# A change to a kernel

A Trainium2 kernel in Tile. Each change is traced through the code before it is run; then its result is given, and at the end why.

## The inputs

From the reference program:

~~~python
D_MODEL = 2048
BATCH = 1
SEQ = 256
DEPTH = 1
CHUNK = 64
Q_BLOCK = 128
ROPE_THETA = 10000.0
NORM_EPS = 1e-6
N_HEADS = 16
N_KV_HEADS = 4
HEAD_DIM = 128
ATTN_WIDTH = N_HEADS * HEAD_DIM
KV_WIDTH = N_KV_HEADS * HEAD_DIM
TOPK_MAX = 256
N_IDX_HEADS = 16
IDX_DIM = 64
SSM_EXPAND = 2
SSM_WIDTH = SSM_EXPAND * D_MODEL
SSM_HEAD_DIM = 64
SSM_HEADS = SSM_WIDTH // SSM_HEAD_DIM
SSM_GROUPS = 8
SSM_STATE = 128
CONV_WIDTH = 4
CONV_CH = SSM_WIDTH + 2 * SSM_GROUPS * SSM_STATE
D_FF = -(-8 * D_MODEL // (3 * 256)) * 256
IN_SIZES = (ATTN_WIDTH, KV_WIDTH, KV_WIDTH, N_IDX_HEADS * IDX_DIM, IDX_DIM, N_IDX_HEADS, SSM_WIDTH, CONV_CH, SSM_HEADS)
IN_COLS = sum(IN_SIZES)
kernel_name = 'hybrid_dsa_ssd_block'
_drawn_inputs = setup_inputs
def setup_inputs(seed: int = 0) -> dict:
    key = jax.random.key(seed)
    ks = jax.random.split(key, 20)
    f32 = jnp.float32
    L = DEPTH
    def nrm(k, shape, fan_in):
        return jax.random.normal(k, shape, f32) * (fan_in ** -0.5)
    def gain(k, shape):
        return 1.0 + 0.02 * jax.random.normal(k, shape, f32)
    dt0 = jnp.exp(jax.random.uniform(ks[8], (L, SSM_HEADS), f32, minval=math.log(1e-3), maxval=math.log(1e-1)))
    return {
        'x': jax.random.normal(ks[0], (BATCH, SEQ, D_MODEL), f32),
        'w_in': nrm(ks[1], (L, D_MODEL, IN_COLS), D_MODEL),
        'w_gate': nrm(ks[2], (L, D_MODEL, 2 * D_MODEL), D_MODEL),
        'w_attn_branch': nrm(ks[3], (L, ATTN_WIDTH, D_MODEL), ATTN_WIDTH),
        'w_ssm_branch': nrm(ks[4], (L, SSM_WIDTH, D_MODEL), SSM_WIDTH),
        'w_out': nrm(ks[5], (L, D_MODEL, D_MODEL), D_MODEL),
        'conv_w': nrm(ks[6], (L, CONV_WIDTH, CONV_CH), CONV_WIDTH),
        'conv_b': 0.02 * jax.random.normal(ks[7], (L, CONV_CH), f32),
        'dt_bias': dt0 + jnp.log(-jnp.expm1(-dt0)),
        'a_log': jnp.log(jax.random.uniform(ks[9], (L, SSM_HEADS), f32, minval=1.0, maxval=16.0)),
        'd_skip': 1.0 + 0.1 * jax.random.normal(ks[10], (L, SSM_HEADS), f32),
        'g_ssm_norm': gain(ks[11], (L, SSM_WIDTH)),
        'g_mix': gain(ks[12], (L, D_MODEL)),
        'g_ffn': gain(ks[13], (L, D_MODEL)),
        'w_ffn_in': nrm(ks[14], (L, D_MODEL, 2 * D_FF), D_MODEL),
        'w_ffn_out': nrm(ks[15], (L, D_FF, D_MODEL), D_FF),
        'g_final': gain(ks[16], (D_MODEL,)),
    }
def setup_inputs(seed=0):
    import zlib
    import numpy as np
    out = dict(_drawn_inputs(seed))
    spreads = {}
    factors = {'conv_b': 3.793, 'g_ssm_norm': 5.338, 'g_ffn': 4.174, 'g_final': 2.904}
    for name, (base, spread) in spreads.items():
        noise = np.random.default_rng([zlib.crc32(name.encode()), seed]).standard_normal(out[name].shape)
        drawn = base * np.exp(spread * noise) if base else spread * noise
        out[name] = __import__('jax').numpy.asarray(drawn.astype(out[name].dtype))
    for name, factor in factors.items():
        out[name] = (out[name] * factor).astype(out[name].dtype)
    return out
~~~

## The kernel

This version passes the check below. Parts that the changes do not touch are left out, as marked.

~~~python
import math
from contextlib import ExitStack, nullcontext
import concourse.bass as bass
import concourse.tile as tile
from concourse import mybir
from concourse._compat import with_exitstack
F32 = mybir.dt.float32
F32R = mybir.dt.float32r
AF = mybir.ActivationFunctionType
ALU = mybir.AluOpType
AX = mybir.AxisListType
P = 128
S = 256
T = S // P
D = 2048
KT = D // P
HD = 128
NH = 16
NKV = 4
NIDX = 16
IDX = 64
TOPK = 64
W_SSM = 4096
GROUPS = 8
SH = 64
HPG = SH // GROUPS
DFF = 5632
NPAIR = DFF // 512
EPS = 1e-6
NEG_VIS = -3.0e38
NEG_SEL = -3.4028e38
NEG_BIAS = -1.0e30
PAIR_GROUPS = ((0, 4, (1, 1, 1, 0)), (4, 8, (1, 1, 1, 0)), (8, 11, None))
QUADS = (1, 1, 1, 0)
MIXES = (
    ((0, 0, 0, 0), ()),
    ((1, 1, 0, 0), ((2, 0), (2, 1), (0, 0), (1, 0), (0, 1), (1, 1), (3, 0), (3, 1))),
    ((1, 1, 1, 0), ((3, 0), (3, 1), (0, 0), (1, 0), (2, 0), (0, 1), (1, 1), (2, 1))),
    ((1, 1, 1, 0), ((3, 0), (3, 1), (0, 1), (0, 0), (1, 0), (2, 0), (1, 1), (2, 1))),
)
START = 4
THREE = (10,)
FOUR = (16,)
NHL = 5
AHEAD = 60
PLAIN = 2
def mix_of(block):
    return MIXES[0 if block < PLAIN else 2 if block in THREE else 3 if block in FOUR else 1]
BANK, FREES, LATER = range(3)
C_GM = 0
C_CW = 16
C_CB = 208
C_GF = 256
C_GS = 272
C_DS = 304
C_N = 336
K_ID = 0
K_TRI = 128
K_T = 256
K_CA = 256
K_SA = 384
K_CI = 512
K_SI = 576
K_V0 = 640
K_V1 = 768
K_N = 1024
@with_exitstack
def hybrid_block(ctx, tc, xt, x, consts, cols, heads, gfin, w_a, w_i, w_m, w_g, w_ab, w_sb, w_o, w_f1, w_f2, out):
    nc = tc.nc
    cp = ctx.enter_context(tc.tile_pool(name="cp", bufs=1))
    wraw = ctx.enter_context(tc.tile_pool(name="wraw", bufs=3))
    whi = ctx.enter_context(tc.tile_pool(name="whi", bufs=NHL))
    wlo = ctx.enter_context(tc.tile_pool(name="wlo", bufs=NHL))
    big = ctx.enter_context(tc.tile_pool(name="big", bufs=11))
    mid = ctx.enter_context(tc.tile_pool(name="mid", bufs=8))
    ev = ctx.enter_context(tc.tile_pool(name="ev", bufs=4))
    sm = ctx.enter_context(tc.tile_pool(name="sm", bufs=2))
    smx_ctx = ctx.enter_context(ExitStack())
    smx = smx_ctx.enter_context(tc.tile_pool(name="smx", bufs=2))
    dp = ctx.enter_context(tc.tile_pool(name="dp", bufs=1, space=bass.MemoryType.DRAM))
    uop = smx_ctx.enter_context(tc.tile_pool(name="uop", bufs=1))
    pctx = ctx.enter_context(ExitStack())
    mm = pctx.enter_context(tc.tile_pool(name="mm", bufs=4, space=bass.MemoryType.PSUM))
    trp = pctx.enter_context(tc.tile_pool(name="trp", bufs=4, space=bass.MemoryType.PSUM))
    uid = [0]
    def nm(s):
        uid[0] += 1
        return f"{s}_{uid[0]}"
    def big_t(shape, dt=F32, name="b"):
        return big.tile(shape, dt, tag="s8", name=nm(name))
    def mid_t(shape, dt=F32, name="m"):
        return mid.tile(shape, dt, tag="s4", name=nm(name))
    def ev_t(shape, name):
        return ev.tile(shape, F32, tag="ev", name=nm(name))
    def tr_t(shape, name="tr"):
        return trp.tile(shape, F32, tag="tr", name=nm(name))
    def sd_t(shape, name="sd"):
        return trp.tile(shape, F32, tag="tr", name=nm(name))
    PRE = 3000
    hi_ops = []
    xt_sb = [big_t([P, 8, S], name="xt") for _ in range(2)]
    def load_xt(k0, k1):
        i = k0 // 8
        nc.sync.dma_start(xt_sb[i][:, k0 % 8 : k0 % 8 + k1 - k0, :], xt[:, k0:k1, :])
    kc = cp.tile([P, K_T], F32, name="kc")
    tabs = mid_t([P, K_N - K_T], name="tabs")
    colp = cp.tile([P, C_N], F32, name="colp")
    headp = cp.tile([SH, 2], F32, name="headp")
    ident = kc[:, K_ID : K_ID + P]
    tri = kc[:, K_TRI : K_TRI + P]
    neg_half = cp.tile([P, T], F32, name="neg_half")
    nc.gpsimd.memset(neg_half, -0.5)
    nc.scalar.activation(cp.tile([P, T], F32, name="early"), neg_half, AF.Copy)
    def ccol(base, i):
        return colp[:, base + i : base + i + 1]
    def rstd_of(ssq, n, name, eng=nc.gpsimd):
        w = ssq.shape[1]
        v = sm.tile([P, w], F32, tag="rv", name=nm("rv"))
        eng.tensor_scalar(v, ssq, 1.0 / n, EPS, ALU.mult, ALU.add)
        r = sm.tile([P, w], F32, tag=name, name=nm(name))
        nc.gpsimd.tensor_tensor(r, v, neg_half[:, :w], ALU.pow)
        q = sm.tile([P, w], F32, tag="rq", name=nm("rq"))
# ... lines 123 to 131 left out
    def hl_tiles():
        return whi.tile([P, 1024], F32R, tag="hi", name=nm("hi")), wlo.tile([P, 1024], F32R, tag="lo", name=nm("lo"))
    def gemm(w, first, N, nk, lhs, before=None, late=0):
        ps = [mm.tile([P, 512], F32, tag="mm", name=nm("mm")) if before is None else tr_t([P, 512], "mm") for _ in range(T)]
        held = []
        def one(t, kt, rh, rl):
            lh, ll = lhs(kt, t)
            o = ps[t][:, :N]
            nc.tensor.matmul(o, lh, rh, start=(kt == 0), stop=False)
            nc.tensor.matmul(o, lh, rl, start=False, stop=False)
            nc.tensor.matmul(o, ll, rh, start=False, stop=(kt == nk - 1))
        kt = 0
        for c in range(nk // 4):
            if before is not None:
                before(c)
            with tc.high_priority(PRE):
                raw = wraw.tile([P, 4, 512], F32, tag="raw", name=nm("raw"))
                rawf = raw.rearrange("p k n -> p (k n)")
                if before is None or c > 0:
                    nc.sync.dma_start(rawf[:, : 4 * N], w[first + c])
                else:
                    for q in range(2):
                        first_load = nc.sync.dma_start(rawf[:, q * N : (q + 1) * N], w[first][:, q * N : (q + 1) * N])
            if before is not None and c == 0:
                with tc.issue_after(first_load.ins):
                    before(0, 1)
                    with tc.high_priority(PRE):
                        nc.sync.dma_start(rawf[:, 2 * N : 4 * N], w[first][:, 2 * N : 4 * N])
            for h in range(2):
                src = rawf[:, 2 * h * N : 2 * (h + 1) * N]
                with tc.high_priority(PRE):
                    if nk - late <= kt < nk - 8:
                        hi, lo = mid_t([P, 1024], F32R, name="hi"), mid_t([P, 1024], F32R, name="lo")
                    else:
                        hi, lo = hl_tiles()
                    step = N if before is not None and kt == 0 else 2 * N
                    for q in range(0, 2 * N, step):
                        o = slice(q, q + step)
                        hi_ops.append(nc.scalar.activation(hi[:, o], src[:, o], AF.Copy))
                        nc.vector.tensor_tensor(lo[:, o], src[:, o], hi[:, o].bitcast(F32), ALU.subtract)
                for k in range(2):
                    rh = hi[:, k * N : (k + 1) * N]
                    rl = lo[:, k * N : (k + 1) * N]
                    for t in range(T):
                        if t > 0 and kt >= nk - late:
                            held.append((t, kt, rh, rl))
                        else:
                            one(t, kt, rh, rl)
                    kt += 1
        for a in held:
            one(*a)
        return ps
    def split(dst_hi, dst_lo, src, g=None):
        if g is None:
            nc.scalar.activation(dst_hi, src, AF.Copy)
            nc.vector.tensor_tensor(dst_lo, src, dst_hi.bitcast(F32), ALU.subtract)
        else:
            nc.scalar.activation(dst_hi, src, AF.Copy, scale=g)
            nc.vector.scalar_tensor_tensor(dst_lo, src, g, dst_hi.bitcast(F32), ALU.mult, ALU.subtract)
    def trans_split(src, dst_hi, dst_lo, gbase=None):
        for h in range(2):
            tp = tr_t([P, 2, S])
            for c in range(2):
                for t in range(T):
                    o = (2 * h + c) * P
                    nc.tensor.transpose(tp[:, c, t * P : (t + 1) * P], src(t, o), ident)
            if gbase is None:
                split(dst_hi[:, 2 * h : 2 * h + 2, :], dst_lo[:, 2 * h : 2 * h + 2, :], tp)
            else:
                for c in range(2):
                    k = 2 * h + c
                    split(dst_hi[:, k, :], dst_lo[:, k, :], tp[:, c, :], colp[:, gbase + k : gbase + k + 1])
    ua = [big_t([P, 2, 8, P], F32R, name="ua") for _ in range(4)]
    def xt_of(k):
        return xt_sb[k // 8][:, k % 8, :]
# ... lines 207 to 219 left out
    def lhs_u(k, t):
        q, j = divmod(k, 4)
        return ua[q][:, 0, 2 * j + t, :], ua[q][:, 1, 2 * j + t, :]
    def lhs_of(hi, lo):
        def f(k, t):
            i, j = divmod(k, 8)
            return hi[i][:, j, t * P : (t + 1) * P], lo[i][:, j, t * P : (t + 1) * P]
        return f
    def lhs_quads(tiles):
        def f(k, t):
            a = tiles[k // 4]
            return a[:, 0, k % 4, t * P : (t + 1) * P], a[:, 1, k % 4, t * P : (t + 1) * P]
        return f
    wzf = smx.tile([P, 512], F32, tag="rtmp", name="wz")[:, :256]
# ... lines 234 to 244 left out
    onec = cp.tile([P, 1], F32, name="onec")
    nc.gpsimd.memset(onec, 1.0)
    rstd = cp.tile([P, T], F32, name="rstd")
    def rs(t):
        return rstd[:, t : t + 1]
    rope = smx.tile([P, 384], F32, tag="rope", bufs=1, name="rope")
    def rope_apply(dst, src, t, nh, half):
# ... lines 252 to 254 left out
        tmp = smx.tile([P, 512], F32, tag="rtmp", name=nm("rtmp"))
# ... lines 256 to 265 left out
        nc.vector.tensor_tensor(tv[:, :, 1, :], sv[:, :, 0, :], sb_, ALU.mult)
        nc.vector.tensor_tensor(dv[:, :, 0, :], dv[:, :, 0, :], tv[:, :, 0, :], ALU.subtract)
        nc.vector.tensor_tensor(dv[:, :, 1, :], dv[:, :, 1, :], tv[:, :, 1, :], ALU.add)
    widx = smx.tile([P, T, NIDX], F32, tag="widx", bufs=1, name="widx")
    dcols = cp.tile([P, 4, SH], F32, name="dcols")
    acum_d = dp.tile([SH, 384], F32, name="acum_d")
    kbd_h = mid_t([P, 2, S], F32R, name="kbdh")
    kbd_l = mid_t([P, 2, S], F32R, name="kbdl")
    isc = [cp.tile([P, P * (t + 1)], F32, name=f"isc{t}") for t in range(T)]
    inits = [tabs[:, K_V0 - K_T : K_V0 - K_T + P], tabs[:, K_V1 - K_T : K_V1 - K_T + S]]
    seen = [False] * T
    def operand_sums(f):
        sub = lambda o, a, b: nc.vector.tensor_tensor(o, a, b, ALU.subtract)
        nc.vector.tensor_tensor(f[:, 4, :], f[:, 1, :], f[:, 3, :], ALU.add)
        sub(f[:, 5, :], f[:, 4, :], f[:, 0, :])
        sub(f[:, 6, :], f[:, 2, :], f[:, 5, :])
        sub(f[:, 7, :], f[:, 0, :], f[:, 1, :])
    us = uop.tile([P, 2, 2, 3, P], F32R, name="us")
    us = [us[:, 0], us[:, 1]]
    uf = []
    for q in range(2):
        f = big_t([P, 8, P], name="uf")
        uf.append(f)
        for k in range(2):
            o = f[:, 2 * k : 2 * k + 2, :].rearrange("p t n -> p (t n)")
            nc.scalar.activation(o, xt_of(4 * q + k), AF.Copy, scale=ccol(C_GM, 4 * q + k))
        operand_sums(f)
        split(us[q][:, 0], us[q][:, 1], f[:, 4:7, :])
    manual = ctx.enter_context(ExitStack())
    manual.enter_context(tc.manual_schedule(engines={mybir.EngineType.PE, mybir.EngineType.Activation}))
    clock, events, count = [0], [], [0]
    sevens, closing = [False], [False]
    def plan_step(job, n):
        n, kind = n if isinstance(n, tuple) else (n, BANK)
        count[0] += 1
        events.append((clock[0] + n, count[0], kind, job))
    def advance(job):
        try:
            plan_step(job, next(job["steps"]))
        except StopIteration:
            job["done"] = True
    def job_of(steps):
        job = {"steps": steps, "done": False}
        advance(job)
        return job
    def finish(job, till=lambda: False):
        while not job["done"] and not till():
            events[:] = [e for e in events if e[3] is not job]
            advance(job)
    def tick(n):
        clock[0] += n
        flush()
        pump()
        fired = False
        for e in sorted(events, key=lambda e: e[:2]):
            if e[0] > clock[0] or e not in events or e[2] != FREES and sevens[0] or e[2] == BANK and (fired or closing[0]):
                continue
            events.remove(e)
            fired = fired or e[2] == BANK
            advance(e[3])
    chunks = []
    def mixed_chunks(w, first, N, mix):
        return [(w, first + 2 * q + part, N, bool(mix[0][q] and part == 0)) for q, part in mix[1]]
    for i in range(2 + GROUPS + 1 + NKV):
        chunks += [(w_m, 8 * i + c, 512, False) for c in range(8)] if i < PLAIN else mixed_chunks(w_m, 8 * i, 512, mix_of(i))
        if i == 2:
            chunks += mixed_chunks(w_i, 0, 384, MIXES[1])
        if 3 <= i <= 2 + GROUPS:
            chunks += [(w_sb, 4 * (i - 3) + c, 512, False) for c in range(4)]
    for i in range(2):
        chunks += mixed_chunks(w_g, 8 * i, 512, mix_of(15 + i))
    ready = {}
    room = [NHL]
    lows = []
    newest = [None]
    def flush():
        for f in lows:
            f()
        lows.clear()
    def feed():
        raws = []
        def load(n):
            w, i, N, _ = chunks[n]
            raw = wraw.tile([P, 4, 512], F32, tag="raw", name=nm("raw")).rearrange("p k n -> p (k n)")
            with tc.high_priority(PRE):
                nc.sync.dma_start(raw[:, : 4 * N], w[i])
            raws.append(raw)
        load(0)
        load(1)
        for n, (w, i, N, seven) in enumerate(chunks):
            raw = raws.pop(0)
            b = ready[n] = {}
            def part(src, *keys):
                w = src.shape[1]
                hi, lo = (v[:, :w] for v in hl_tiles())
                nc.scalar.activation(hi, src, AF.Copy)
                flush()
                def low():
                    newest[0] = nc.vector.tensor_tensor(lo, src, hi.bitcast(F32), ALU.subtract).ins
                lows.append(low)
                u = w // len(keys)
                for j, k in enumerate(keys):
                    b[k] = hi[:, j * u : (j + 1) * u], lo[:, j * u : (j + 1) * u]
            def ask():
                while room[0] == 0:
                    yield
                room[0] -= 1
            tile_of = lambda j, m=1: raw[:, j * N : (j + m) * N]
            if seven:
                yield from ask()
                flush()
                ta, tb = (mid_t([P, 1024], name="ts")[:, : 2 * N] for _ in range(2))
                nc.vector.tensor_tensor(ta, tile_of(2, 2), tile_of(1, 2), ALU.subtract)
                part(tile_of(0, 2), 0, 1)
                if n + 2 < len(chunks):
                    load(n + 2)
                yield from ask()
                part(ta, 4, 5)
                nc.vector.tensor_tensor(tb[:, :N], tile_of(3), ta[:, :N], ALU.subtract)
                nc.vector.tensor_tensor(tb[:, N:], tile_of(0), tb[:, :N], ALU.subtract)
                yield from ask()
                part(tb, 6, 7)
                yield from ask()
                part(tile_of(3), 3)
            else:
                for k in range(2):
                    yield from ask()
                    part(tile_of(2 * k, 2), k)
                    if k == 0 and n + 2 < len(chunks):
                        load(n + 2)
    feeder = feed()
    def pump():
        next(feeder, None)
    at = [0]
    def operand(n, key):
        if key not in ready.get(n, ()):
            pump()
        flush()
        return ready[n][key]
    def give():
        room[0] += 1
        pump()
    def products(ps, left, alloc, a, uses):
        begun = set()
        for c, b in uses:
            if c not in ps:
                ps[c] = alloc(c)
                begun.add(c)
        for x, part in ((a[0], 0), (a[0], 1), (a[1], 0)):
            for c, b in uses:
                left[c] -= 1
                nc.tensor.matmul(ps[c], x, b[part], start=c in begun, stop=left[c] == 0)
                begun.discard(c)
    def plain_chunk(ps, left, alloc, a_of, n, cuts, edge, done=None, close=False):
        steps = [(k, t) for k in range(2) for t in range(T)]
        if edge:
            steps.sort(key=lambda u: u[1])
        for k, t in steps:
            hi, lo = operand(n, k)
            products(ps, left, alloc, a_of(k, t), [((t, i), (hi[:, o : o + m], lo[:, o : o + m])) for i, (o, m) in enumerate(cuts)])
            if t == T - 1:
                give()
            if done is not None and k == 1:
                done(t)
            closing[0] = close and (k, t) >= (0, 1)
            tick(6)
        closing[0] = False
    def bank(n):
        return lambda c: mm.tile([P, 512], F32, tag="mm", name=nm("mm"))[:, :n]
    def plain(nk, N, lhs, done):
        ps = {}
        left = {(t, i): 3 * nk for t in range(T) for i in range(2)}
        for c in range(nk // 2):
            n = at[0]
            at[0] += 1
            first, last = c == 0, c == nk // 2 - 1
            plain_chunk(ps, left, bank(N), lambda k, t: lhs(2 * c + k, t), n, ((0, N), (N, N)), first or last,
                        (lambda t: done(t, ps[t, 0], ps[t, 1])) if last else None)
    last_add = [None]
    third = None
    def mixed(block=None, alloc=ev_t, N=512, scaled=False):
        mix, order = MIXES[1] if block is None else mix_of(block)
        n7 = sum(mix)
        left = {1: 3 * n7, 5: 3 * n7, 6: 3 * n7, 7: 3 * n7, (1, 1): 3 * (KT - 2 * n7)}
        left.update({c: 3 * (KT - n7) for c in ((0, 0), (0, 1), (1, 0))})
        ps, x = {}, {}
        get = lambda c: tr_t([P, 512], f"p{c}")[:, :N] if isinstance(c, int) else bank(N)(c)
        def add(o, i, v):
            last_add[0] = nc.vector.tensor_tensor(x[o], ps[i], x[v], ALU.add).ins
        def done(t):
            for i, o in enumerate(((1, 2), (3, 4))[t]):
                if i == 0 and scaled:
                    last_add[0] = nc.vector.scalar_tensor_tensor(x[o], ps[t, i], rs(t), x[o], ALU.mult, ALU.add).ins
                else:
                    add(o, (t, i), o)
        made = 0
        for j, (q, part) in enumerate(order):
            n = at[0]
            at[0] += 1
            if not (mix[q] and part == 0):
                k0 = 0 if not mix[q] and part == 0 else 4
                last = j == len(order) - 1
                if last and scaled:
                    for t in range(T):
                        nc.scalar.activation(x[2 * t + 1], x[2 * t + 1], AF.Copy, scale=rs(t))
                plain_chunk(ps, left, get, lambda k, t: op_u(q, k0 + 2 * k + t), n, ((0, N), (N, N)), j == 0 or last, done if last else None, j + 1 < len(order) and mix[order[j + 1][0]] and order[j + 1][1] == 0)
                continue
            finish(third if mix[2] else operands)
            sevens[0] = True
            made += 1
            for m, (c, l, r) in enumerate(((1, 0, 1), ((0, 0), 2, 0), (7, 1, 5), (5, 8, 4), (6, 9, 6), ((1, 0), 3, 7), ((0, 1), 12, 3))):
                products(ps, left, get, op_u(q, 13 if l == 1 and q == 2 else l), [(c, operand(n, r))])
                if m % 2 or m == 6:
                    give()
                if made == n7:
                    if c == 1:
                        xa, xb = alloc([P, T, 512], name="xa"), alloc([P, T, 512], name="xb")
                        x.update({1: xa[:, 0, :N], 3: xa[:, 1, :N], 2: xb[:, 0, :N], 4: xb[:, 1, :N]})
                        nc.scalar.activation(x[1], ps[1], AF.Copy)
                    elif c == 6:
                        add(2, 6, 1)
                        add(3, 7, 2)
                        add(4, 5, 3)
                        add(2, 5, 2)
                tick(3)
            sevens[0] = made < n7
        return (x[1], x[3]), (x[2], x[4])
    def index_pairs(tok, npair, h0):
        for pr in range(npair):
            tq = tr_t([P, S])
            for t in range(T):
                nc.tensor.transpose(tq[:, t * P : (t + 1) * P], tok[:, t, pr * P : (pr + 1) * P], ident)
            tmp = mid_t([P, 2, S], F32R, name="qtmp")
            qh, ql = tmp[:, 0, :], tmp[:, 1, :]
            nc.scalar.activation(qh, tq, AF.Copy)
            yield (3, FREES)
            nc.vector.tensor_tensor(ql, tq, qh.bitcast(F32), ALU.subtract)
            yield 15
            for t in range(T):
                n = P * (t + 1)
                dots = sd_t([P, 2, S])
                tt = slice(t * P, (t + 1) * P)
                nc.tensor.matmul(dots[:, :, :n], qh[:, tt], kbd_h[:, :, :n], start=True, stop=False)
                nc.tensor.matmul(dots[:, :, :n], qh[:, tt], kbd_l[:, :, :n], start=False, stop=False)
                nc.tensor.matmul(dots[:, :, :n], ql[:, tt], kbd_h[:, :, :n], start=False, stop=True)
                rl = smx.tile([P, 2, S], F32, tag="rtmp", name=nm("relu"))
                nc.scalar.activation(rl[:, :, :n], dots[:, :, :n], AF.Relu)
# ... lines 513 to 519 left out
    def head_steps():
        raw = big_t([P, T, 400], name="rawa")
        for t in range(T):
            nc.scalar.activation(raw[:, t, :], ps_a[t][:, :400], AF.Copy)
        yield (6, FREES)
        sq2 = sm.tile([P, T, 2], F32, tag="sq2", bufs=1, name="sq2")
        xin = [big_t([P, D], name="xin") for _ in range(T)]
        for t in range(T):
            nc.scalar.dma_start(xin[t], x[t * P : (t + 1) * P, :])
# ... lines 529 to 534 left out
        ssq = sm.tile([P, T], F32, tag="ssq", name="ssq_x")
# ... lines 536 to 542 left out
        yield (3, FREES)
        wk0 = mid_t([P, 1024], name="wk0")
        wk1 = mid_t([P, 1024], name="wk1")
        kdup = wk0[:, 0:256].rearrange("p (t n) -> p t n", t=T)
        dtok = wk0[:, 256:384].rearrange("p (t n) -> p t n", t=T)
# ... lines 548 to 559 left out
        tp = tr_t([P, S])
# ... lines 561 to 593 left out
        tp = tr_t([P, S])
# ... lines 595 to 604 left out
        tp = tr_t([P, 4, SH])
# ... lines 606 to 608 left out
    def operand_steps():
        for q, f in enumerate(uf):
            nc.scalar.activation(ua[q][:, 0, 1, :], f[:, 7, :], AF.Copy)
        yield (6, FREES)
        for q, f in enumerate(uf):
            nc.vector.tensor_tensor(ua[q][:, 1, 1, :], f[:, 7, :], ua[q][:, 0, 1, :].bitcast(F32), ALU.subtract)
    def third_steps():
# ... lines 616 to 629 left out
        yield (6, LATER)
    def op_u(q, i):
        if i < 8:
            return ua[q][:, 0, i, :], ua[q][:, 1, i, :]
        j = {8: 0, 9: 1, 12: 2, 13: 3}[i]
        return us[q][:, 0, j, :], us[q][:, 1, j, :]
    def index_steps(v):
# ... lines 637 to 646 left out
        for t in range(T):
            for r in range(TOPK // 8):
                m8 = sm.tile([P, 8], F32, tag="m8", name=nm("m8"))
# ... lines 650 to 654 left out
    for _ in range(3):
# ... lines 656 to 679 left out
    def convs(v, cb, dst):
        for n in range(2):
            yield 6
            yield from conv_steps(v[n], cb + n, dst[:, 4 * n : 4 * n + 4, :])
    bT = big_t([P, 8, S], name="bT")
    cT = big_t([P, 8, S], name="cT")
    def plain_u():
        xa, xb = ev_t([P, T, 512], name="xa"), ev_t([P, T, 512], name="xb")
        def done(t, *banks):
            for v, p in zip((xa, xb), banks):
                nc.scalar.activation(v[:, t, :], p, AF.Copy, scale=rs(t))
        plain(KT, 512, lhs_u, done)
        return (xa[:, 0, :], xa[:, 1, :]), (xb[:, 0, :], xb[:, 1, :])
    conv_b = job_of(convs(plain_u(), 8, bT))
    v = plain_u()
    operands = job_of(operand_steps())
    finish(conv_b)
    conv_c = job_of(convs(v, 10, cT))
    def paced(v):
        return nc.gpsimd.tensor_copy(sm.tile([P, 1], F32, tag="pace", bufs=1, name=nm("pace")), v[:, 0:1]).ins
    first_e = paced(v[0][0])
    first_x = []
    acc_d = dp.tile([S, D], F32, name="acc_d")
    def decay_steps(g, Es):
        for q in range(2):
            E = big_t([P, 4, 384], name="E")
# ... lines 706 to 715 left out
        cbm = smx.tile([P, 384], F32, tag="cbm", bufs=1, name=nm("cbm"))
# ... lines 717 to 732 left out
    def decay(g):
        Es = []
        decays[g] = Es, job_of(decay_steps(g, Es))
    def ssm_steps(g, xk, z, res):
# ... lines 737 to 778 left out
        yh = mid_t([P, 4, S], F32R, name="yh")
        yl = mid_t([P, 4, S], F32R, name="yl")
# ... lines 781 to 801 left out
        part = smx.tile([P, 512], F32, tag="rtmp", name=nm("ysq"))[:, :S]
# ... lines 803 to 807 left out
        sq = sm.tile([P, T], F32, tag="ssq", name=nm("ssq"))
        nc.vector.tensor_copy(sq, sqp)
        res.append(rstd_of(sq, 512, "rsg"))
    def ssm_out(g, job, res):
        finish(job, lambda: res)
        yh, yl = res[:2]
        for nb in range(0, 4, 2):
            part = big_t([P, T, 1024], name="sums")
            def done(t, *banks):
                finish(job)
                for n, p in enumerate(banks):
                    nc.scalar.activation(part[:, t, n * 512 : (n + 1) * 512], p, AF.Copy, scale=res[2][:, t : t + 1])
                d = acc_d[t * P : (t + 1) * P, nb * 512 : (nb + 2) * 512]
                if g == 0:
                    nc.gpsimd.dma_start(d, part[:, t, :])
                else:
                    nc.gpsimd.dma_start(d, part[:, t, :], accum_op=ALU.add)
# ... lines 825 to 844 left out
    def heads_T(tok, dst):
        for h in range(2):
            tp = tr_t([P, 2, S])
            for c in range(2):
                for t in range(T):
                    o = (2 * h + c) * P
                    nc.tensor.transpose(tp[:, c, t * P : (t + 1) * P], tok[:, t, o : o + P], ident)
            nc.scalar.activation(dst[:, 2 * h : 2 * h + 2, :], tp, AF.Copy)
            yield 6
    vh = big_t([P, 2, T, 512], F32R, name="vh")
    kTt = mid_t([P, 4, S], name="kT")
    def key_steps(k, v):
        kt_ = mid_t([P, T, 512], name="ktok")
        for t in range(T):
            rope_apply(kt_[:, t, :], k[t], t, 4, 64)
            yield (6, FREES)
            nc.scalar.activation(vh[:, 0, t, :], v[t], AF.Copy, scale=rs(t))
            yield (3, FREES)
            nc.vector.scalar_tensor_tensor(vh[:, 1, t, :], v[t], rs(t), vh[:, 0, t, :].bitcast(F32), ALU.mult, ALU.subtract)
            yield (3, FREES)
        yield 6
        yield from heads_T(kt_, kTt)
# ... lines 867 to 871 left out
    acc = [big_t([P, D], name="acc") for _ in range(T)]
    ya_hi = [big_t([P, 8, S], F32R, name="yah") for _ in range(2)]
    ya_lo = [big_t([P, 8, S], F32R, name="yal") for _ in range(2)]
    def attn_steps(j, q, sg):
# ... lines 876 to 884 left out
        for t in range(T):
# ... lines 886 to 898 left out
            mx = sm.tile([P, 4], F32, tag="mx", name=nm("mx"))
            top = nc.vector.tensor_reduce(mx, sc, AX.X, ALU.max, negate=True)
            den = sm.tile([P, 4], F32, tag="den", name=nm("den"))
# ... lines 902 to 914 left out
        def spread(t, s):
            tp = tr_t([P, 512])
            for h in range(4):
                nc.tensor.transpose(tp[:, h * P : (h + 1) * P], scs[t][0][:, h, s * P : (s + 1) * P], ident)
            pT = pTs[t, s] = mid_t([P, 2, 512], F32R, name="pT")
            nc.scalar.activation(pT[:, 0, :], tp, AF.Copy)
            yield (6, FREES)
            nc.vector.tensor_tensor(pT[:, 1, :], tp, pT[:, 0, :].bitcast(F32), ALU.subtract)
        def values(t):
            av = sd_t([P, 4, P], name="av")
            avf = av.rearrange("p h q -> p (h q)")
            jd = slice(j * HD, (j + 1) * HD)
            for s in range(t + 1):
                pT = pTs[t, s]
                nc.tensor.matmul(avf, vh[:, 0, s, jd], pT[:, 0, :], start=(s == 0), stop=False)
                nc.tensor.matmul(avf, vh[:, 0, s, jd], pT[:, 1, :], start=False, stop=False)
                nc.tensor.matmul(avf, vh[:, 1, s, jd], pT[:, 0, :], start=False, stop=(s == t))
            i, o = divmod(4 * j, 8)
            yh, yl = (v[i][:, o : o + 4, t * P : (t + 1) * P] for v in (ya_hi, ya_lo))
            nc.scalar.activation(yh, av, AF.Copy)
            yield (6, FREES)
            nc.vector.tensor_tensor(yl, av, yh.bitcast(F32), ALU.subtract)
        yield from spread(0, 0)
        yield 6
        yield from spread(1, 0)
        yield 6
        yield from spread(1, 1)
        yield 6
        yield from values(0)
        yield 6
        yield from values(1)
        yield (48, LATER)
        for t in range(T):
            a = acc[t][:, j * 512 : (j + 1) * 512]
            with tc.issue_after(top.ins):
                nc.vector.tensor_tensor(a, a, sg[t], ALU.mult)
    def load_acc(j):
        c = slice(j * 512, (j + 1) * 512)
        for t in range(T):
            nc.gpsimd.dma_start(acc[t][:, c], acc_d[t * P : (t + 1) * P, c])
    load_acc(0)
    for j in range(NKV):
        v = mixed(3 + GROUPS + j)
        if j + 1 < NKV:
            with tc.issue_after(paced(v[0][0])):
                load_acc(j + 1)
        attn = job_of(attn_steps(j, *v))
    sga = []
    for nb in range(0, 4, 2):
        gate = mixed(3 + GROUPS + NKV + nb // 2, ev_t if nb == 0 else mid_t)
        if nb == 2:
            finish(attn)
        for v in gate:
            for t in range(T):
                nc.scalar.activation(v[t], v[t], AF.Sigmoid, scale=rs(t))
            sga.append(v)
    manual.close()
    smx_ctx.close()
    xtra = [ctx.enter_context(tc.tile_pool(name="xtra", bufs=1, reuse_waits="tile"))]
    lhs_ya = lhs_of(ya_hi, ya_lo)
    mT = []
    for nb in range(4):
        ps = gemm(w_ab, 4 * nb, 512, KT, lhs_ya)
        sg = sga[nb]
        for t in range(T):
            a = acc[t][:, nb * 512 : (nb + 1) * 512]
            nc.vector.tensor_tensor(sg[t], ps[t], sg[t], ALU.mult)
            nc.vector.tensor_tensor(a, a, sg[t], ALU.add)
        m = big_t([P, 2, 4, S], F32R, name="mT")
        trans_split(lambda t, c: acc[t][:, nb * 512 + c : nb * 512 + c + P], m[:, 0], m[:, 1])
        mT.append(m)
    shifted = [None]
    def quad_steps(q):
        f = big_t([P, 16, P], name="opf")
        for h in range(2):
            tp = tr_t([P, 2, S])
            for c in range(2):
                for t in range(T):
                    o = (4 * q + 2 * h + c) * P
                    nc.tensor.transpose(tp[:, c, t * P : (t + 1) * P], h_sb[t][:, o : o + P], ident)
            for c in range(2):
                k = 2 * h + c
                shifted[0] = nc.scalar.activation(
                    f[:, 2 * k : 2 * k + 2, :], tp[:, c, :].rearrange("p (t n) -> p t n", t=T), AF.Copy, scale=ccol(C_GF, 4 * q + k)
                ).ins
        yield None
        sub = lambda o, a, b: nc.vector.tensor_tensor(o, a, b, ALU.subtract)
        pairs = f[:, 0:8, :].rearrange("p (k t) n -> p k t n", t=T)
        if QUADS[q]:
            nc.vector.tensor_tensor(f[:, 8, :], f[:, 1, :], f[:, 3, :], ALU.add)
            sub(f[:, 9, :], f[:, 8, :], f[:, 0, :])
            sub(f[:, 1, :], f[:, 0, :], f[:, 1, :])
            sub(f[:, 12, :], f[:, 2, :], f[:, 9, :])
            sub(f[:, 10:12, :], pairs[:, 2:4, 0, :], pairs[:, 2:4, 1, :])
        else:
            sub(f[:, 8:12, :], pairs[:, :, 0, :], pairs[:, :, 1, :])
        a = big_t([P, 2, 8, P], F32R, name="opa")
        b = mid_t([P, 2, 4, P], F32R, name="opb")
        split(a[:, 0], a[:, 1], f[:, 0:8, :])
        split(b[:, 0], b[:, 1], f[:, 8:12, :])
        if QUADS[q]:
            split(ext[:, q, 0, :], ext[:, q, 1, :], f[:, 12, :])
        def get(i):
            if i < 8:
                return a[:, 0, i, :], a[:, 1, i, :]
            if i < 12:
                return b[:, 0, i - 8, :], b[:, 1, i - 8, :]
            return ext[:, q, 0, :], ext[:, q, 1, :]
        yield get
    def halves(raw, cuts):
        out = {}
        for i, n in cuts:
            hi, lo = (v[:, : n * 512] for v in hl_tiles())
            src = raw[:, i : i + n, :].rearrange("p k n -> p (k n)")
            nc.scalar.activation(hi, src, AF.Copy)
            low = nc.vector.tensor_tensor(lo, src, hi.bitcast(F32), ALU.subtract)
            out["low"] = low.ins
            for j in range(n):
                out[i + j] = hi[:, j * 512 : (j + 1) * 512], lo[:, j * 512 : (j + 1) * 512]
        return out
    nts = [0]
    def fetch(w, i, seven):
        with tc.high_priority(PRE):
            raw = wraw.tile([P, 4, 512], F32, tag="raw", name=nm("raw"))
            nc.sync.dma_start(raw.rearrange("p k n -> p (k n)"), w[i])
            if not seven:
                return halves(raw, ((0, 2), (2, 2)))
            b = halves(raw, ((0, 2),))
            nts[0] += 1
            ta = mid_t([P, 2, 512], name="ta")
            tb = mid_t([P, 2, 512], name="tb") if nts[0] % 2 else xtra[0].tile([P, 2, 512], F32, tag="tb", name=nm("tb"))
            nc.vector.tensor_tensor(ta, raw[:, 2:4, :], raw[:, 1:3, :], ALU.subtract)
            nc.vector.tensor_tensor(tb[:, 0, :], raw[:, 3, :], ta[:, 0, :], ALU.subtract)
            b["last"] = nc.vector.tensor_tensor(tb[:, 1, :], raw[:, 0, :], tb[:, 0, :], ALU.subtract)
            for base, t in ((6, tb), (4, ta)):
                for j, v in halves(t, ((0, 2),)).items():
# ... lines 1051 to 1053 left out
            return b
    lhs_m = lhs_quads(mT)
    h_sb = [big_t([P, D], name="h") for _ in range(T)]
    ops = []
    ext = mid_t([P, 4, 2, P], F32R, name="opx")
    sq4 = sm.tile([P, T, 4], F32, tag="sq4", name="sq4_h")
    for nb in range(4):
        xr = ev_t([P, T, 512], "xr")
        for t in range(T):
            nc.gpsimd.dma_start(xr[:, t, :], x[t * P : (t + 1) * P, nb * 512 : (nb + 1) * 512])
        ps = gemm(w_o, 4 * nb, 512, KT, lhs_m)
# ... lines 1065 to 1079 left out
    ssq2 = sm.tile([P, T], F32, tag="ssq", name="ssq_h")
    nc.vector.tensor_reduce(ssq2, sq4, AX.X, ALU.add)
    rstd2 = cp.tile([P, T], F32, name="rstd2")
    nc.vector.tensor_copy(rstd2, rstd_of(ssq2, D, "rs0"))
    pctx.close()
    mm = ctx.enter_context(tc.tile_pool(name="mmf", bufs=7, space=bass.MemoryType.PSUM, reuse_waits="tile"))
    trp = ctx.enter_context(tc.tile_pool(name="trf", bufs=1, space=bass.MemoryType.PSUM, reuse_waits="tile"))
    sq5 = sm.tile([P, T, 5], F32, tag="sq5", bufs=1, name="sq5")
    def block7(w, first, quads, get, ahead=None, after=None):
        n7 = sum(quads)
        n1 = 4 * len(quads) - 2 * n7
        left = {i: 3 * n7 for i in (1, 6, 7)}
# ... lines 1092 to 1094 left out
        ps = {}
        def prod(i, a, b):
            start = i not in ps
            if start:
                ps[i] = tr_t([P, 512], "p8") if i == 8 else mm.tile([P, 512], F32, tag="mm", name=nm(f"p{i}"))
            with tc.issue_after(after) if i == 8 and start else nullcontext():
                for j, (x, y) in enumerate(((a[0], b[0]), (a[0], b[1]), (a[1], b[0]))):
                    left[i] -= 1
                    nc.tensor.matmul(ps[i], x, y, start=start and j == 0, stop=left[i] == 0)
        order = [(q, part) for q in range(len(quads)) for part in range(2)]
# ... lines 1105 to 1132 left out
    def act_ops(src, seven, ext):
        a = big_t([P, 2, 8, P], F32R, name="act")
        f = xtra[0].tile([P, 7, P], F32, tag="f", name=nm("actf")) if seven else None
        for h in range(2):
# ... lines 1137 to 1152 left out
            else:
                split(a[:, 0, 4 * h : 4 * h + 4, :], a[:, 1, 4 * h : 4 * h + 4, :], tv)
        def get(i):
            if i < 8:
                return a[:, 0, i, :], a[:, 1, i, :]
            j = {8: 0, 9: 1, 12: 2}[i]
            for (eh, el), o, n in ext:
                if o <= j < o + n:
                    return eh[:, j - o, :], el[:, j - o, :]
        return get, a, ins.ins
    def pair(p, seven, ext):
        ps = block7(w_f1, 8 * p, QUADS, lambda q, i: ops[q](i), ahead if p == 0 else None)
# ... lines 1165 to 1167 left out
        add = lambda o, i, b: nc.vector.tensor_tensor(o, ps[i], b, ALU.add)
# ... lines 1169 to 1181 left out
        return act_ops(lambda t, o: (x2, x3)[t][:, o : o + P], seven, ext)
    def down7(first, quads, gets, after):
        for b in range(2):
            ps = block7(w_f2, first + 2 * len(quads) * b, quads, lambda q, i: gets[q](i), None, after)
# ... lines 1186 to 1188 left out
            def to_h(t, n, v):
                hv = h_sb[t][:, (2 * b + n) * 512 : (2 * b + n + 1) * 512]
                nc.vector.tensor_tensor(hv, hv, v, ALU.add)
# ... lines 1192 to 1206 left out
    for p0, p1, quads in PAIR_GROUPS:
        end = p1 == NPAIR
        acts = []
        if quads is not None:
            exb = big_t([P, 2, 8, P], F32R, name="actx")
            exs = xtra[0].tile([P, 2, 1, P], F32R, tag="ax", name=nm("actx"))
# ... lines 1213 to 1229 left out
        def lhs_a(k, t):
            return acts[k // 4][0](2 * (k % 4) + t)
        for nb in range(4):
# ... lines 1233 to 1244 left out
    for t in range(T):
        ssq3 = sm.tile([P, 1], F32, tag="ssq3", name=nm("ssq3"))
        nc.vector.tensor_reduce(ssq3, sq5[:, t, :], AX.X, ALU.add)
        r3 = rstd_of(ssq3, D, "rs3", nc.vector)
        for nb in range(4):
            a = hg[t][:, nb * 512 : (nb + 1) * 512]
            if t == 0 or nb == 1:
                nc.scalar.activation(a, a, AF.Copy, scale=r3)
            else:
                nc.vector.tensor_scalar_mul(a, a, r3)
            (nc.sync, nc.scalar)[nb % 2].dma_start(out[t * P : (t + 1) * P, nb * 512 : (nb + 1) * 512], a)
def _layout(inp):
    import numpy as np
    def f(name):
        return np.asarray(inp[name])
    def pack(w, cols, k0=0, k1=None):
        b = w[k0:k1, cols[0] : cols[1]]
        n = cols[1] - cols[0]
        c = b.shape[0] // 512
        return b.reshape(c, 4, 128, n).transpose(0, 2, 1, 3).reshape(c, 128, 4 * n)
    x = f("x")[0]
    w_in = f("w_in")[0]
    wg, wab, wsb, wo = f("w_gate")[0], f("w_attn_branch")[0], f("w_ssm_branch")[0], f("w_out")[0]
    wf1, wf2 = f("w_ffn_in")[0], f("w_ffn_out")[0]
    a = {}
    a["xt"] = np.ascontiguousarray(x.reshape(S, KT, P).transpose(2, 1, 0))
    a["x"] = np.ascontiguousarray(x)
    tok = np.arange(S, dtype=np.float32)
# ... lines 1273 to 1285 left out
    a["consts"] = cst
    a["cols"] = np.ascontiguousarray(np.concatenate([
        f("g_mix")[0].reshape(KT, P).T, f("conv_w")[0].reshape(4 * 48, P).T, f("conv_b")[0].reshape(48, P).T,
        f("g_ffn")[0].reshape(KT, P).T, f("g_ssm_norm")[0].reshape(32, P).T,
        np.repeat(f("d_skip")[0], 64).reshape(32, P).T], axis=1))
    a["heads"] = np.ascontiguousarray(np.stack([f("dt_bias")[0], f("a_log")[0]], axis=1))
    a["gfin"] = np.ascontiguousarray(f("g_final"))
    def pack2(n0, n1):
        b = np.concatenate([n0, n1], axis=1)
        n = b.shape[1]
        return b.reshape(-1, 2, 128, n).transpose(0, 2, 1, 3).reshape(-1, 128, 2 * n)
    def blocks(w, k0=0, k1=None):
        return np.concatenate([pack2(w[k0:k1, s : s + 512], w[k0:k1, s + 512 : s + 1024]) for s in range(0, D, 1024)])
    def pack7(n0, n1, quads):
        t = []
        for q, seven in enumerate(quads):
            r = [(n0[k * 128 : (k + 1) * 128], n1[k * 128 : (k + 1) * 128]) for k in range(4 * q, 4 * q + 4)]
            t.append(np.concatenate([r[1][0], r[0][0], r[0][1], r[1][1]] if seven else [*r[0], *r[1]], axis=1))
            t.append(np.concatenate([*r[2], *r[3]], axis=1))
        return np.stack(t)
    wa = np.concatenate([w_in[:, 3840:4176], w_in[:, 14416:14480]], axis=1)
    a["w_a"] = np.ascontiguousarray(pack(wa, (0, 400)))
    a["w_i"] = pack7(w_in[:, 3072:3456], w_in[:, 3456:3840], MIXES[1][0])
    u_cols = lambda s: w_in[:, s : s + 512]
    pairs = [(u_cols(12368), u_cols(12880)), (u_cols(13392), u_cols(13904))]
    pairs += [(u_cols(8272 + 512 * g), u_cols(4176 + 512 * g)) for g in range(GROUPS)]
    pairs += [(u_cols(2048), u_cols(2560))]
    pairs += [(u_cols(512 * j), wg[:, 2048 + 512 * j : 2560 + 512 * j]) for j in range(NKV)]
    a["w_m"] = np.concatenate([pack7(*p, mix_of(i)[0]) for i, p in enumerate(pairs)])
    a["w_g"] = np.concatenate([pack7(wg[:, b : b + 512], wg[:, b + 512 : b + 1024], mix_of(15 + i)[0]) for i, b in enumerate(range(0, D, 1024))])
    a["w_ab"] = np.concatenate([pack(wab, (s, s + 512)) for s in range(0, D, 512)])
    a["w_sb"] = np.concatenate([blocks(wsb, 512 * g, 512 * (g + 1)) for g in range(GROUPS)])
    a["w_o"] = np.concatenate([pack(wo, (s, s + 512)) for s in range(0, D, 512)])
    a["w_f1"] = np.concatenate([
        pack7(wf1[:, 512 * p : 512 * (p + 1)], wf1[:, DFF + 512 * p : DFF + 512 * (p + 1)], QUADS) for p in range(NPAIR)])
    a["w_f2"] = np.concatenate([
        pack7(wf2[512 * p0 : 512 * p1, b : b + 512], wf2[512 * p0 : 512 * p1, b + 512 : b + 1024], quads)
        for p0, p1, quads in PAIR_GROUPS if quads is not None for b in range(0, D, 1024)
    ] + [pack(wf2, (s, s + 512), 512 * PAIR_GROUPS[-1][0], DFF) for s in range(0, D, 512)])
    return a
def kernel(**inputs):
    import numpy as _np
    import concourse.bacc as _bacc
    import concourse.tile as _tile
    from concourse import mybir as _mybir
    from concourse.bass_utils import run_bass_kernel_spmd as _run
    nc = _bacc.Bacc("TRN2", target_bir_lowering=False, num_devices=1, dynamic_dma_scratch_size=4096)
    arrays, args = {}, []
    for name, a in _layout(inputs).items():
        arrays[f"in_{name}_dram"] = a
        args.append(nc.dram_tensor(f"in_{name}_dram", a.shape, _mybir.dt.from_np(a.dtype), kind="ExternalInput").ap())
    args.append(nc.dram_tensor("out_0_dram", (S, D), _mybir.dt.float32, kind="ExternalOutput").ap())
    with _tile.TileContext(nc, schedule_with_timeline_sim=True) as tc:
        hybrid_block(tc, *args)
    r = _run(nc, [arrays], core_ids=[0])
    return _np.asarray(r.results[0]["out_0_dram"]).reshape(1, S, D)
~~~

## The check

Each version is built for the chip and then run in the instruction-level simulator with its race detector on. The run must end, and the outputs must be finite and agree with the reference within bounds. A version can fail by a data race, a semaphore race, a deadlock, NaN or inf, wrong values, a read of memory that it has not written, or a refusal by the build. The simulator fills memory that was never written with NaN and refuses most reads of bytes that still belong to an earlier tile. Tile gives a tile its slot at its first write; tiles of one tag take their slots in the order in which the code first writes them, while other ready work may be reordered; a deadlock over slots is found when the kernel is built.

## Change 1, to the kernel above

~~~diff
--- before.py
+++ after.py
@@ -38,6 +38,11 @@
     ((1, 1, 1, 0), ((3, 0), (3, 1), (0, 0), (1, 0), (2, 0), (0, 1), (1, 1), (2, 1))),
     ((1, 1, 1, 0), ((3, 0), (3, 1), (0, 1), (0, 0), (1, 0), (2, 0), (1, 1), (2, 1))),
 )
+BRANCH = (
+    ((1,1,1,0), ((3, 0), (3, 1), (0, 1), (0, 0), (1, 0), (2, 0), (1, 1), (2, 1))),
+    ((1,1,1,1), ((0, 1), (0, 0), (1, 0), (2, 0), (3, 0), (1, 1), (2, 1), (3, 1))),
+)
+PACE = (12, 6, 12, 6)
 START = 4
 THREE = (10,)
 FOUR = (16,)
@@ -334,6 +339,8 @@
             chunks += [(w_sb, 4 * (i - 3) + c, 512, False) for c in range(4)]
     for i in range(2):
         chunks += mixed_chunks(w_g, 8 * i, 512, mix_of(15 + i))
+    for i in range(2):
+        chunks += mixed_chunks(w_ab, 8 * i, 512, BRANCH[i])
     ready = {}
     room = [NHL]
     lows = []
@@ -443,8 +450,9 @@
                         (lambda t: done(t, ps[t, 0], ps[t, 1])) if last else None)
     last_add = [None]
     third = None
-    def mixed(block=None, alloc=ev_t, N=512, scaled=False):
-        mix, order = MIXES[1] if block is None else mix_of(block)
+    def mixed(block=None, alloc=ev_t, N=512, scaled=False, plan=None, op=None, sums=None):
+        mix, order = plan or (MIXES[1] if block is None else mix_of(block))
+        op = op or op_u
         n7 = sum(mix)
         left = {1: 3 * n7, 5: 3 * n7, 6: 3 * n7, 7: 3 * n7, (1, 1): 3 * (KT - 2 * n7)}
         left.update({c: 3 * (KT - n7) for c in ((0, 0), (0, 1), (1, 0))})
@@ -468,13 +476,13 @@
                 if last and scaled:
                     for t in range(T):
                         nc.scalar.activation(x[2 * t + 1], x[2 * t + 1], AF.Copy, scale=rs(t))
-                plain_chunk(ps, left, get, lambda k, t: op_u(q, k0 + 2 * k + t), n, ((0, N), (N, N)), j == 0 or last, done if last else None, j + 1 < len(order) and mix[order[j + 1][0]] and order[j + 1][1] == 0)
+                plain_chunk(ps, left, get, lambda k, t: op(q, k0 + 2 * k + t), n, ((0, N), (N, N)), j == 0 or last, done if last else None, j + 1 < len(order) and mix[order[j + 1][0]] and order[j + 1][1] == 0)
                 continue
-            finish(third if mix[2] else operands)
+            finish(sums or (third if mix[2] else operands))
             sevens[0] = True
             made += 1
             for m, (c, l, r) in enumerate(((1, 0, 1), ((0, 0), 2, 0), (7, 1, 5), (5, 8, 4), (6, 9, 6), ((1, 0), 3, 7), ((0, 1), 12, 3))):
-                products(ps, left, get, op_u(q, 13 if l == 1 and q == 2 else l), [(c, operand(n, r))])
+                products(ps, left, get, op(q, 13 if op is op_u and l == 1 and q == 2 else l), [(c, operand(n, r))])
                 if m % 2 or m == 6:
                     give()
                 if made == n7:
@@ -968,26 +976,83 @@
             for t in range(T):
                 nc.scalar.activation(v[t], v[t], AF.Sigmoid, scale=rs(t))
             sga.append(v)
+    uy = {}
+    def branch_sums(quads):
+        for q in quads:
+            f = mid_t([P, 8, P], name="yf")
+            i, o = divmod(4 * q, 8)
+            yh, yl = (v[i][:, o : o + 2, :].rearrange("p k n -> p (k n)") for v in (ya_hi, ya_lo))
+            nc.vector.tensor_tensor(f[:, 0:4, :].rearrange("p k n -> p (k n)"), yh.bitcast(F32), yl.bitcast(F32), ALU.add)
+            operand_sums(f)
+            u = mid_t([P, 2, 4, P], F32R, name="uy")
+            uy[q] = u
+            yield (3, FREES)
+            nc.scalar.activation(u[:, 0], f[:, 4:8, :], AF.Copy)
+            yield (3, FREES)
+            nc.vector.tensor_tensor(u[:, 1], f[:, 4:8, :], u[:, 0].bitcast(F32), ALU.subtract)
+            yield (3, FREES)
+    def branch_op(plan):
+        def op(q, i):
+            j = {8: 0, 9: 1, 12: 2, 1: 3}.get(i)
+            if plan[0][q] and j is not None:
+                return uy[q][:, 0, j, :], uy[q][:, 1, j, :]
+            k, t = divmod(i, T)
+            k += 4 * q
+            v = (x[k // 8][:, k % 8, t * P : (t + 1) * P] for x in (ya_hi, ya_lo))
+            return tuple(v)
+        return op
+    mT = []
+    def gated(nb, v, t):
+        sg = sga[nb]
+        a = acc[t][:, nb * 512 : (nb + 1) * 512]
+        nc.vector.tensor_tensor(sg[t], v[t], sg[t], ALU.mult)
+        nc.vector.tensor_tensor(a, a, sg[t], ALU.add)
+    def branch_out():
+        m = big_t([P, 2, 4, S], F32R, name="mT")
+        mT.append(m)
+        return m
+    def turned(nb, m, h):
+        tp = tr_t([P, 2, S])
+        for c in range(2):
+            for t in range(T):
+                o = nb * 512 + (2 * h + c) * P
+                nc.tensor.transpose(tp[:, c, t * P : (t + 1) * P], acc[t][:, o : o + P], ident)
+        nc.scalar.activation(m[:, 0, 2 * h : 2 * h + 2, :], tp, AF.Copy)
+        yield (3, FREES)
+        nc.vector.tensor_tensor(m[:, 1, 2 * h : 2 * h + 2, :], tp, m[:, 0, 2 * h : 2 * h + 2, :].bitcast(F32), ALU.subtract)
+    def branch_steps(nb, v):
+        yield PACE[2]
+        for i in range(2):
+            for t in range(T):
+                with tc.issue_after(newest[0]):
+                    gated(nb + i, v[i], t)
+                yield PACE[3]
+            m = branch_out()
+            yield PACE[0]
+            for h in range(2):
+                yield from turned(nb + i, m, h)
+                yield PACE[1]
+    for i, plan in enumerate(BRANCH):
+        sums = job_of(branch_sums([q for q in range(4) if plan[0][q] and q not in uy]))
+        v = mixed(plan=plan, op=branch_op(plan), sums=sums)
+        if i == 0:
+            turn = job_of(branch_steps(0, v))
+    finish(turn)
     manual.close()
     smx_ctx.close()
     xtra = [ctx.enter_context(tc.tile_pool(name="xtra", bufs=1, reuse_waits="tile"))]
-    lhs_ya = lhs_of(ya_hi, ya_lo)
-    mT = []
-    for nb in range(4):
-        ps = gemm(w_ab, 4 * nb, 512, KT, lhs_ya)
-        sg = sga[nb]
-        for t in range(T):
-            a = acc[t][:, nb * 512 : (nb + 1) * 512]
-            nc.vector.tensor_tensor(sg[t], ps[t], sg[t], ALU.mult)
-            nc.vector.tensor_tensor(a, a, sg[t], ALU.add)
-        m = big_t([P, 2, 4, S], F32R, name="mT")
-        trans_split(lambda t, c: acc[t][:, nb * 512 + c : nb * 512 + c + P], m[:, 0], m[:, 1])
-        mT.append(m)
+    for i in range(2):
+        for t in range(T):
+            gated(2 + i, v[i], t)
+        m = branch_out()
+        trans_split(lambda t, c: acc[t][:, (2 + i) * 512 + c : (2 + i) * 512 + c + P], m[:, 0], m[:, 1])
     shifted = [None]
     def quad_steps(q):
         f = big_t([P, 16, P], name="opf")
-        for h in range(2):
-            tp = tr_t([P, 2, S])
+        tps = [tr_t([P, 2, S]) for _ in range(2)]
+        if q == 3:
+            tps.reverse()
+        for h, tp in enumerate(tps):
             for c in range(2):
                 for t in range(T):
                     o = (4 * q + 2 * h + c) * P
@@ -1313,7 +1378,7 @@
     pairs += [(u_cols(512 * j), wg[:, 2048 + 512 * j : 2560 + 512 * j]) for j in range(NKV)]
     a["w_m"] = np.concatenate([pack7(*p, mix_of(i)[0]) for i, p in enumerate(pairs)])
     a["w_g"] = np.concatenate([pack7(wg[:, b : b + 512], wg[:, b + 512 : b + 1024], mix_of(15 + i)[0]) for i, b in enumerate(range(0, D, 1024))])
-    a["w_ab"] = np.concatenate([pack(wab, (s, s + 512)) for s in range(0, D, 512)])
+    a["w_ab"] = np.concatenate([pack7(wab[:, b : b + 512], wab[:, b + 512 : b + 1024], BRANCH[i][0]) for i, b in enumerate(range(0, D, 1024))])
     a["w_sb"] = np.concatenate([blocks(wsb, 512 * g, 512 * (g + 1)) for g in range(GROUPS)])
     a["w_o"] = np.concatenate([pack(wo, (s, s + 512)) for s in range(0, D, 512)])
     a["w_f1"] = np.concatenate([
~~~

### Trace

1. The diff, in order.
- `BRANCH` and `PACE` are new constants: two plans of quads and orders, and step delays (12, 6, 12, 6).
- `chunks` gains 16 `w_ab` chunks after `w_g`.
- `mixed` gains `plan`, `op` and `sums`; both operand reads go through `op`.
- `branch_sums` writes `uy[q]` from `ya_hi`/`ya_lo`, using tag "s4" (8 slots).
- `branch_op`, `gated`, `branch_out`, `turned` and `branch_steps` are new. They touch `sga`, `acc`, tag "s8" and tag "tr".
- Two `mixed` calls replace the four `gemm` calls, and the results land in tag "ev" (4 slots).
- `quad_steps` asks for both `tr` tiles first and reverses them for q = 3.
- `_layout` packs `w_ab` with `pack7`.

2. Does the packed order match the chunk order? `mixed_chunks(w_ab, 8 * i, ...)` indexes `first + 2 * q + part`, and `pack7` appends part 0 then part 1 for each quad, 8 chunks per column pair. For i = 1, (0,1) is chunk 9 and (0,0) is chunk 8 with the seven flag. `at[0]` walks the same order. The weights agree.

3. Are the product counts right with four sevens? n7 = 4 gives `left[(1,1)]` = 3·8 = 24. The four part-1 chunks give 2 k each, so 8·3 = 24. `(0,0)` has 36: 24 from plain chunks and 12 from sevens. Keys 1, 5, 6 and 7 have 12 each, from 4·3. For n7 = 3, `(1,1)` is 30: three part-1 chunks give 18 and the plain quad gives 12. Every stop flag is reached.

4. Do the operands match? `f[:, 0:4]` takes k0t0, k0t1, k1t0, k1t1 from a contiguous [P,2,256] slice, 512 elements. `operand_sums` fills 4 to 7. `u` holds them as j = 0 to 3, and `{8: 0, 9: 1, 12: 2, 1: 3}` names f4, f5, f6 and f7. In the old scheme index 1 was `f[:, 7, :]` too. For the plain quad 3 of plan 0, `plan[0][q]` is 0, so i = 1 reads `ya` k0t1. Plain parts use i = 4 to 7, which are not in the map. The 13 substitution needs `op is op_u`, so it is off here. `finish(sums)` emits the writers of `uy` before the first seven. All are SBUF operands on ScalarE, VectorE or TensorE, and F32R is written by computing instructions.

5. Does tag "s4" fit? In branch 1 the live tiles are gate 1's two results, `uy[0..2]`, `uy[3]`, and the transient `ta` and `tb`: 8 in 8. `yf` for quad 3 is finished before `finish(sums)` returns, though `ta` may already be held by the feeder; that makes at most 8 with `uy[3]`. It is tight but closes on the tiles that can be counted.

6. Who holds tag "ev"? `gate = mixed(..., ev_t if nb == 0 else mid_t)` puts gate 0's `xa` and `xb` in "ev". They stay in `sga[0]` and `sga[1]` until `gated(0, ...)` and `gated(1, ...)`. The last attention values are fully read by `finish(attn)`. Branch 0 calls `mixed(plan=plan, op=..., sums=sums)` with the default `alloc=ev_t`: two more tiles, last read by `gated(0)` and `gated(1)`. That is 4 of 4 slots. Branch 1 also defaults to `ev_t`, so it needs a fifth and a sixth. Is a `gated` call emitted before they are first written?

7. The clock, with branch 0 ended at clock C. `turn = job_of(branch_steps(0, v))` runs to `yield PACE[2]`, a plain 12, so kind is BANK and it is due at C + 12. Branch 1 begins with plain chunk (0,1). At j = 0, `edge` sorts the steps to (0,0), (1,0), (0,1), (1,1), and `close` is true because the next item is (0,0) of a seven quad.
- Step (0,0): clock C + 6, closing false; the event is not due.
- Step (1,0): `(1,0) >= (0,1)` is true, so closing is true. Clock is C + 12, due, but BANK with `closing[0]` is skipped.
- Steps (0,1) and (1,1): C + 18 and C + 24, skipped in the same way.

Then `sevens[0] = True`, and `e[2] != FREES and sevens[0]` skips it in every tick of the sevens. The four sevens (0,0), (1,0), (2,0), (3,0) follow each other, and `sevens[0] = made < n7` stays true after the first three. `finish(sums)` advances only `sums`.

8. In the fourth seven, `made == n7` and m = 0 gives c = 1: `xa, xb = alloc(...)` and `nc.scalar.activation(x[1], ps[1], AF.Copy)`. This is the first write of the fifth "ev" tile. No `gated` has been emitted. A release depends on all accessors of the tile, so each of the four slots waits for a `gated` that comes later in the code.

9. Could the later `gated` still run ahead, since VectorE is not under the manual schedule? `manual_schedule` covers PE and Activation, so ScalarE keeps code order and everything after the `x[1]` copy waits behind it. The first tick with BANK allowed is in plain chunk (1,1), after the seven's remaining `give()` calls. There `with tc.issue_after(newest[0])` ties `gated(0, ·, 0)` behind the newest low subtraction. Is that subtraction tied to a ScalarE copy behind `x[1]`? With NHL = 5 pairs, at most five parts stand ready at m = 0: the rest of this seven and one more. The gives at m = 1, 3, 5 and 6 each pump new `part` calls, whose `nc.scalar.activation(hi, src, AF.Copy)` comes after `x[1]`, and `flush` sets `newest[0]` to their subtractions.

10. The cycle is: `x[1]` copy waits for an "ev" slot; the slot waits for `gated`; `gated` waits for the newest `lo` subtraction; that one reads a `hi` whose ScalarE copy is ordered after the `x[1]` copy. Taking branch 0's tiles as the slot changes nothing, because their last readers are the same `gated` calls.

11. The remaining places. The q = 3 reversal changes which `tr` object is written first, but slots are given at first write, two of four, so it is neutral. `turned` evacuates both halves before its tile is dropped. `finish(turn)` precedes `manual.close()`, so no job is left unfinished. `gated(2 + i, ...)` reads gate 1's tiles and branch 1's, with ordinary dependencies.

12. Weighing: arithmetic, layout and counts agree. The one fault is over slots of "ev": six live tiles in four slots, with the freeing readers held back by the BANK rule until past the fifth tile's first write. It follows from code order alone, on every schedule, so the forecast is a deadlock found when the kernel is built.

Verdict before the run: it deadlocks (chance of passing: 8 in 100).

### Result

The version deadlocked.

~~~text
DeadlockException: Deadlock detected!
Tile xa_1905_9840 (needed by I-9842, InstActivation from kernel.py::492) is waiting for a slot of tag 'ev' of pool 'ev' (bufs=4); all of that tag's slots are held by xa_1659_8682, xa_1834_9534, xb_1660_8683, xb_1835_9535.
Tile raw_1935_10052 (needed by I-10053, InstDMACopy from kernel.py::156) is waiting for a slot of tag 'raw' of pool 'wraw' (bufs=3); all of that tag's slots are held by raw_1884_9749, raw_1895_9793, raw_1904_9834.
If the tiles on a line above must be live at the same time, raise bufs= for their tag or give some of them another tag.
  line 1403, in kernel: with _tile.TileContext(nc, schedule_with_timeline_sim=True) as tc:
~~~

## Trying a fix

Steps 6 to 8 found it. The waiting `xa_1905_9840` is branch 1's, copied at line 492; holders `xa_1659_8682`, `xb_1660_8683` are likely gate 0's and `xa_1834_9534`, `xb_1835_9535` branch 0's. Kind BANK on `PACE[2]` and `PACE[3]` holds back `gated(0, ...)`, which uses no bank and frees both `xa` slots.

~~~diff
--- before.py
+++ after.py
@@ -1022,10 +1022,10 @@
         nc.vector.tensor_tensor(m[:, 1, 2 * h : 2 * h + 2, :], tp, m[:, 0, 2 * h : 2 * h + 2, :].bitcast(F32), ALU.subtract)
     def branch_steps(nb, v):
-        yield PACE[2]
+        yield (PACE[2], FREES)
         for i in range(2):
             for t in range(T):
                 with tc.issue_after(newest[0]):
                     gated(nb + i, v[i], t)
-                yield PACE[3]
+                yield (PACE[3], FREES)
             m = branch_out()
             yield PACE[0]
~~~

With FREES, `gated` for t = 0 is emitted at C + 12 and for t = 1 at C + 18, before the first seven. That frees two "ev" slots, gate 0's `xa` and branch 0's `xa`, for branch 1's pair. The `newest[0]` subtraction is then an already emitted one, so no cycle remains. The transposes stay BANK. The risk is tag "s4", at 8 of 8 with `ta` and `tb`, and the untested tail after the branches. Chance of passing: 77 in 100.

The patched version passed the check.

The run confirms that lifting the BANK rule from the two `yield` lines with `PACE[2]` and `PACE[3]` in `branch_steps` ends the deadlock, with `uy[3]` and the q = 3 reversal still in; it was not run on a chip. It does not test the `newest[0]` edge alone. The patch cures the fault. It gives up only the hold on `gated` in closing and seven stretches and, for those events, the limit of one BANK event in a tick. Passing branch 1 another tag through `alloc` is another place, its space unchecked.

## Why change 1 failed

The rule comes from the code (`tick`) and the message. An event of kind BANK is skipped while `closing[0]` or `sevens[0]` holds, and one of kind FREES is not, so the kind decides whether a freeing reader is emitted before the next first write of its tag.

Before the change each `gemm` result stayed in its PSUM tiles and was read by code that stood directly behind it. It took no slot of "ev", and no event stood between.

On a chip. The build stops while the instructions are being ordered, so no program exists and nothing reaches a chip.

The trace in hindsight. The forecast was right. Steps 7 and 8 decided it: they ran the clock through the opening chunk and found the fifth "ev" tile's first write ahead of every `gated`. The edge of steps 9 and 10 through `newest[0]` is not named by the message and stays likely. Step 12's "from code order alone" claims too much: by step 9 VectorE is outside the manual schedule, so without such an edge a `gated` that stands later in the code might still be scheduled ahead.

Step 5's "at most 8" did not follow how far the feeder has run ahead. The patched version keeps `uy[3]` and passed, so tag "s4" closes without a deadlock in that order, though the run does not show the count. Step 11's "two of four" rests on left-out lines that call `quad_steps`, since the later pool `trf` has `bufs=1`. The patched version keeps the reversal and passed, so the reversal is harmless to the check, whichever pool serves it.

To carry over. When a job that frees tiles is paced by events, as `branch_steps` is by `tick`, run the clock through the next block's order and check that enough freeing readers are emitted before the next tiles of that tag are first written, or that nothing keeps the later ones from being scheduled ahead of that write. Count every stretch in which `closing` or `sevens` holds those events back. Where the hold would reach past that first write, one cure is to give the freeing step the kind that is not held.
